# A change to a kernel

A Trainium2 kernel in raw Bass. Each change is traced through the code before it is run; then its result is given, and at the end why.

## The inputs

From the reference program:

~~~python
D_MODEL = 1024
BATCH = 1
SEQ = 128
DEPTH = 1
DEC_BATCH = 1
DEC_SEQ = 256
PAST_LEN = 128
GRID_W = 64
N_HEADS = 8
HEAD_DIM = 64
V_DIM = 2 * HEAD_DIM
AXIS_DIM = HEAD_DIM // 2
ROPE_THETA = 10000.0
N_FOURIER_GROUPS = 4
FOURIER_GROUP = D_MODEL // N_FOURIER_GROUPS
D_FF = 2816
N_EXPERTS = 8
TOP_K = 2
Q_BLOCK = 128
EPS = 1e-6
SUBLN_EPS = 1e-5
N_MOD = 6
LAMBDA_INIT_0 = 0.8 - 0.6 * math.exp(-0.3 * 0)
kernel_name = "hybrid_diffattn_fnet_prefix_diffusion_step"
F32 = jnp.float32
_drawn_inputs = setup_inputs
def setup_inputs(seed: int = 0) -> dict:
    key = jax.random.key(seed)
    ks = iter(jax.random.split(key, 40))
    nrm = lambda shape, s: jax.random.normal(next(ks), shape, F32) * s
    gain = lambda n: 1.0 + 0.02 * jax.random.normal(next(ks), (n,), F32)
    d = D_MODEL
    inv_d = d ** -0.5
    return {
        "x_prompt": nrm((BATCH, SEQ, d), 1.0),
        "x_sample": nrm((DEC_BATCH, DEC_SEQ, d), 1.0),
        "c": nrm((DEC_BATCH, d), 1.0),
        "cache_k_0": nrm((DEC_BATCH, PAST_LEN, N_HEADS, 2 * HEAD_DIM), 1.0),
        "cache_v_0": nrm((DEC_BATCH, PAST_LEN, N_HEADS, V_DIM), 1.0),
        "c_ctx": nrm((d,), 1.0),
        "ada_w_0": nrm((d, N_MOD * d), 0.5 * inv_d),
        "ada_b_0": nrm((N_MOD * d,), 0.02),
        "norm1_g_0": gain(d),
        "norm2_g_0": gain(d),
        "w_qkv_0": nrm((d, 3 * N_HEADS * 2 * HEAD_DIM), inv_d),
        "lambda_q1_0": nrm((HEAD_DIM,), 0.1),
        "lambda_k1_0": nrm((HEAD_DIM,), 0.1),
        "lambda_q2_0": nrm((HEAD_DIM,), 0.1),
        "lambda_k2_0": nrm((HEAD_DIM,), 0.1),
        "subln_g_0": gain(V_DIM),
        "w_o_0": nrm((N_HEADS * V_DIM, d), inv_d),
        "w_gu_0": nrm((d, 2 * D_FF), inv_d),
        "w_down_0": nrm((D_FF, d), D_FF ** -0.5),
        "ada_w_1": nrm((d, N_MOD * d), 0.5 * inv_d),
        "ada_b_1": nrm((N_MOD * d,), 0.02),
        "norm1_g_1": gain(d),
        "norm2_g_1": gain(d),
        "w_fourier_1": nrm((d, d), inv_d),
        "w_router_1": nrm((d, N_EXPERTS), inv_d),
        "w_gu_e_1": nrm((N_EXPERTS, d, 2 * D_FF), inv_d),
        "w_down_e_1": nrm((N_EXPERTS, D_FF, d), D_FF ** -0.5),
        "final_norm_g": gain(d),
    }
def setup_inputs(seed=0):
    import zlib
    import numpy as np
    out = dict(_drawn_inputs(seed))
    spreads = {}
    factors = {'norm1_g_0': 3.117,
     'norm2_g_0': 5.082,
     'lambda_k1_0': 3.571,
     'lambda_q2_0': 3.299,
     'lambda_k2_0': 4.447,
     'subln_g_0': 8.0,
     'norm1_g_1': 52.994,
     'norm2_g_1': 8.987,
     'final_norm_g': 9.599,
     'cache_k_0': 8.0,
     'cache_v_0': 8.0}
    for name, (base, spread) in spreads.items():
        noise = np.random.default_rng([zlib.crc32(name.encode()), seed]).standard_normal(out[name].shape)
        drawn = base * np.exp(spread * noise) if base else spread * noise
        out[name] = __import__('jax').numpy.asarray(drawn.astype(out[name].dtype))
    for name, factor in factors.items():
        out[name] = (out[name] * factor).astype(out[name].dtype)
    return out
~~~

## The kernel

This version passes the check below. Parts that the changes do not touch are left out, as marked.

~~~python
from contextlib import ExitStack
import numpy as np
import concourse.bass as bass
from concourse import mybir
F32 = mybir.dt.float32
F32R = mybir.dt.float32r
I32 = mybir.dt.int32
U32 = mybir.dt.uint32
ALU = mybir.AluOpType
ACT = mybir.ActivationFunctionType
AX = mybir.AxisListType
P = 128
D = 1024
KC = D // P
TILES = 3
TOK = TILES * P
GATE_GROUPS = (1, 2, 4, 5)
# ... lines 18 to 26 left out
SCALE = HD ** -0.5
HALF = 512
UNIT = 2048
RAW = 6
RING = 3
def ffn_units():
    out = []
    for c in range(FFC):
        out += [("gu", c, 0), ("gu", c, 1)]
        if c:
            out.append(("down", c - 1, 0))
    return out + [("down", FFC - 1, 0)]
FFN_UNITS = ffn_units()
NU = len(FFN_UNITS)
QKV_UNITS = [("qkv", n, kh) for n in range(6) for kh in range(2)]
ADA_FROM = len(QKV_UNITS) - KC
# ... lines 43 to 52 stand in the diff
def stream_before_experts():
    s = [("ada", 0, k) for k in range(KC)]
    for i, u in enumerate(QKV_UNITS):
        s.append(u)
        if i >= ADA_FROM:
            s.append(("ada", 1, i - ADA_FROM))
    wo = [("wo", n, kh) for n in range(2) for kh in range(2)]
    for i in range(ITEMS):
        if i in SPLIT_WO_AT:
# ... lines 62 to 68 stand in the diff
SPLIT_AT = [u for u, it in enumerate(STREAM) if it[0] != "ada"]
ADA_AT = [u for u, it in enumerate(STREAM) if it[0] == "ada"]
QKV0, WO0 = 0, len(QKV_UNITS)
FFN0 = WO0 + 4
WF0 = FFN0 + NU
MOE0 = WF0 + 4
MOE_U0 = len(STREAM)
EXTRA = (2 * TOK) // (P + 1)
CHUNKS = ((0, 1024), (1024, 1024), (2048, 768))
NC = len(CHUNKS)
RINGM = 4
AHEAD = 3
LAST = N_EXP - 1
TURN_K = 2
TURN_X_K = 5
def moe_units():
    def gu(e, c):
        return [("gu", e, c, k) for k in range(KC)]
# ... lines 87 to 102 left out
def build(nc, t):
    with ExitStack() as ctx:
# ... lines 105 to 109 left out
        raw = sb("raw", [P, RAW, UNIT])
# ... lines 111 to 121 left out
        wr = sb("wr", [P, KC, N_EXP])
# ... lines 123 to 125 left out
        cond_t = sb("cond_t", [P, 2, KC])
        cond = sb("cond", [P, KC, 32])
        modv = sb("modv", [P, 6, 2, KC, 2])
        mod_a = sb("mod_a", [P, 4, KC, 2])
# ... lines 130 to 185 left out
        def phase_h(s):
            return (sb("h_hi", [P, KC, TOK], F32R, s), sb("h_lo", [P, KC, TOK], F32R, s))
# ... lines 188 to 193 left out
        def dense(s):
            sb("skip_h", [P, 2, KC, TOK], F32, s)
            h32 = sb("h32", [P, KC, TOK], F32, s)
# ... lines 197 to 216 left out
        def zero_tile(s):
            sb("skip_dense", [P, 2 * KC * TOK + KC * TOK + TILES * D + 2 * HALF + 2 * P + 4 * 256 + TILES * D], F32, s)
# ... lines 219 to 234 left out
        def one_or_other(s):
            with ExitStack() as q:
                xe = sb("xe", [P, 2, 2, KC, P], F32R, q)
            with ExitStack() as q:
                more = (sb("x_tok", [P, KC, P], F32, q), sb("x_hT", [P, 2, P], F32, q), sb("x_y", [P, D], F32, q))
            sb("xe_space", [P, 2, 2, KC, P], F32, s)
# ... lines 241 to 260 left out
        raw_loaded = [sem(f"raw_loaded{i}") for i in range(RAW)]
        hi_ready, lo_ready, unit_used, ada_used = map(sem, ("hi_ready", "lo_ready", "unit_used", "ada_used"))
# ... lines 263 to 265 left out
        lane_loaded, gates_ready, gvecs_loaded, xn_last, cnt_ps, x_scaled, cols_ready = map(
            sem, ("lane_loaded", "gates_ready", "gvecs_loaded", "xn_last", "cnt_ps", "x_scaled", "cols_ready"))
# ... lines 268 to 270 left out
        mrow_ready, modT_ps, modv_ready, mod_a_ready = map(
            sem, ("mrow_ready", "modT_ps", "modv_ready", "mod_a_ready"))
        ssq_ready, msq_ready, rstd_ready, xn_ready, xT_ps, h32_ready, h32_upper, hhi_ready, hlo_ready, x_upd = map(
            sem, ("ssq_ready", "msq_ready", "rstd_ready", "xn_ready", "xT_ps", "h32_ready", "h32_upper", "hhi_ready", "hlo_ready", "x_upd"))
# ... lines 275 to 278 left out
        gbc_ps, gbc_sb, proj_acc = map(sem, ("gbc_ps", "gbc_sb", "proj_acc"))
# ... lines 280 to 312 left out
        def slot_view(slot, kind):
# ... lines 314 to 318 left out
            if kind == "ada":
                return s
            return s.rearrange("p (k n) -> p k n", k=4)
        def used_by(kind, e, c):
            return MOE0 + last_of(kind, e, c) + 1
# ... lines 324 to 330 left out
        GATE_BANKS = (7, 3, 4, 5)
        NORMS = ((0, 0, 0, 1, 16), (1, 1, 2, 0, 24), (3, 0, 3, 1, 32), (4, 1, 5, 0, 40))
        @block.sync
        def _(sp):
            def load(slot, kind, a, b, source=None, loaded=raw_loaded):
                dst = slot_view(slot, kind)
                if kind == "ada":
                    src = ada_rows[a // 3][:, b, (a % 3) * UNIT:(a % 3 + 1) * UNIT]
                elif kind == "gu":
                    src = gu_source(source[0], a, b)
                elif kind == "down":
                    src = down_source(source[1], a)
                else:
                    src = w_rows[kind][:, b * 4:b * 4 + 4, a * HALF:a * HALF + HALF]
                if kind == "gu":
                    for g in range(2):
                        sp.dma_start(dst[:, :, g, :], src[:, :, g, :]).then_inc(loaded[slot], 16)
                else:
                    sp.dma_start(dst, src).then_inc(loaded[slot], 16)
            for r, src in enumerate((t["c_ctx"], t["c"].rearrange("b n -> (b n)"))):
                sp.dma_start(cvecs[8 * r:8 * r + 8, :], src.rearrange("(k p) -> k p", p=P)).then_inc(cvecs_loaded, 16)
            for u, (kind, a, b) in enumerate(STREAM):
                if u >= RAW:
                    before = u - RAW
                    if STREAM[before][0] == "ada":
                        sp.wait_ge(ada_used, ADA_AT.index(before) + 1)
                    else:
                        sp.wait_ge(lo_ready, SPLIT_AT.index(before) + 1)
                load(u % RAW, kind, a, b, (t["w_gu_0"], t["w_down_0"]))
                if u == 3:
                    sp.dma_start(x[:, 0, :], t["x_prompt"].rearrange("b p n -> (b p) n")).then_inc(x_loaded, 16)
                    sp.dma_start(x[:, 1:3, :], t["x_sample"].rearrange("b (t p) n -> (b p) t n", p=P)).then_inc(x_loaded, 16)
            for m in range(NM):
                slot = (MOE_U0 + m) % RAW
                sp.wait_ge(lo_ready, MOE0 + m - RAW + 1)
                dst = raw[:, slot, 0:width(m)]
                if MU[m][0] == "gu":
                    dst = dst.rearrange("p (u n) -> p u n", u=2)
                sp.dma_start(dst, moe_source(m)).then_inc(raw_loaded[slot], 16)
            sp.wait_ge(meta_ready, 1)
            blocks = sp.value_load(meta[0:1, EXTRA:EXTRA + 1], min_val=0, max_val=EXTRA)
            sp.wait_ge(lo_ready, MOE0 + NM)
            with sp.If(blocks > 0):
                with sp.Fori(0, EXTRA) as b:
                    e = sp.value_load(meta[0:1, bass.ds(b, 1)], min_val=0, max_val=N_EXP - 1)
                    for m, (kind, c, kh) in enumerate(FFN_UNITS):
                        if m < RING:
                            sp.wait_ge(x_sel, b + 1)
                        else:
                            sp.wait_ge(x_used, NU * b + m - RING + 1)
                        load(m % RING, kind, c, kh, (t["w_gu_e_1"][e], t["w_down_e_1"][e]), x_loaded_w)
            sp.end_ifs()
            sp.wait_ge(ctx_stored, 32)
            sp.wait_ge(y_stored, 48)
        x_unit_loaded, x_slot_total = [], [0] * RING
        for m in range(NU):
            x_slot_total[m % RING] += 32 if FFN_UNITS[m][0] == "gu" else 16
            x_unit_loaded.append(x_slot_total[m % RING])
        per_slot = [0] * RAW
        loaded_at = []
        for u, (kind, a, b) in enumerate(STREAM):
            per_slot[u % RAW] += 32 if kind == "gu" else 16
            loaded_at.append(per_slot[u % RAW])
        moe_loaded = []
        for m in range(NM):
            per_slot[(MOE_U0 + m) % RAW] += 16
            moe_loaded.append(per_slot[(MOE_U0 + m) % RAW])
        def wait_loaded(eng, u):
            eng.wait_ge(raw_loaded[u % RAW], loaded_at[u])
        def wait_moe_loaded(eng, m):
            eng.wait_ge(raw_loaded[(MOE_U0 + m) % RAW], moe_loaded[m])
        @block.gpsimd
        def _(pool):
            def load_bias(g):
                b = t[f"ada_b_{g // 3}"]
                for j in range(4):
                    src = b[(g % 3) * UNIT + j * HALF:(g % 3) * UNIT + (j + 1) * HALF]
                    pool.dma_start(mrow[32 * j:32 * j + 32, g % 2, :],
                                   src.partition_broadcast(32)).then_inc(bias_loaded[g], 16)
            pool.memset(mhalf[:], -0.5).then_inc(const_ready, 1)
            pool.memset(ones[:], 1.0).then_inc(const_ready, 1)
            load_bias(0)
# ... lines 413 to 454 left out
            def norm_pool(n):
                for k in range(TILES):
                    pool.wait_ge(ssq_ready, 3 * n + k + 1)
                    pool.tensor_scalar(msq[:, n, k:k + 1], ssq[:, n, k:k + 1], 1.0 / D, EPS,
                                       ALU.mult, ALU.add).then_inc(msq_ready, 1)
                    pool.wait_ge(msq_ready, 3 * n + k + 1)
                    pool.tensor_tensor(rstd[:, n, k:k + 1], msq[:, n, k:k + 1], mhalf[:, 0:1],
                                       ALU.pow).then_inc(rstd_ready, 1)
            pool.wait_ge(const_ready, 2)
            norm_pool(0)
            load_bias(1)
            for c, name in enumerate(("rope_cos", "rope_sin")):
                pool.dma_start((cos, sin)[c][:], t[name].rearrange("(t p) n -> p t n", p=P)).then_inc(rope_loaded, 16)
            for c, name in enumerate(("cache_k_0", "cache_v_0")):
                pool.dma_start(gbc[:, c, :], t[name].rearrange("b p h d -> (b p) (h d)")).then_inc(cache_loaded, 16)
            pool.dma_start(lane[:], t["lane"]).then_inc(lane_loaded, 16)
            pool.dma_start(dft_ch[:], t["dft_ch"].rearrange("(k p) n -> p k n", p=P)).then_inc(dft_loaded, 16)
            pool.dma_start(dft_p[:], t["dft_p"].rearrange("p (k n) -> p k n", k=2)).then_inc(dft_loaded, 16)
            pool.dma_start(dft_s[:], t["dft_s"].rearrange("(k p) (c n) -> p k c n", p=P, c=2)).then_inc(dft_loaded, 16)
            pool.dma_start(iota[:], t["iota"]).then_inc(route_loaded, 16)
            pool.dma_start(tri[:], t["tri"]).then_inc(route_loaded, 16)
            pool.dma_start(wr[:], t["w_router_1"].rearrange("(k p) n -> p k n", p=P)).then_inc(route_loaded, 16)
            pool.wait_ge(modv_ready, 1)
            load_bias(2)
            pool.wait_ge(qkv_sb, 3 * 3 + 1)
            pool.dma_start(t["k_ctx"], kbuf[:, 0, :]).then_inc(ctx_stored, 16)
# ... lines 481 to 488 stand in the diff
                pool.wait_ge(o_sum, i + 1)
                pool.tensor_scalar(o_msq[:, k, h:h + 1], o_ssq[:, k, h:h + 1], 1.0 / P, SUBLN_EPS,
                                   ALU.mult, ALU.add).then_inc(o_ms, 1)
                pool.wait_ge(o_ms, i + 1)
                pool.tensor_tensor(o_rstd[:, k, h:h + 1], o_msq[:, k, h:h + 1], mhalf[:, 0:1],
                                   ALU.pow).then_inc(o_rs, 1)
# ... lines 495 to 509 stand in the diff
                    pool.wait_ge(xe_ps, 2 * e)
                pool.indirect_dma_start(xg[:], None, rows_dram, bass.IndirectOffsetOnAxis(ap=pick_to[:, e:e + 1], axis=0)
                                        ).then_inc(xg_loaded, 16)
            def send_rows(e):
                pool.wait_ge(y_sb, e + 1)
                if e:
                    pool.wait_ge(y_sent, 16 * e)
                pool.indirect_dma_start(acc_dram, bass.IndirectOffsetOnAxis(ap=send_to[:, e:e + 1], axis=0), y_rows[:],
                                        None, compute_op=ALU.add).then_inc(y_sent, 16)
            pool.wait_ge(idx_first, 1)
            pool.wait_ge(rows_stored, 16 * TILES)
            bring_rows(0)
            pool.wait_ge(idx_ready, 1)
            bring_rows(1)
            further_blocks()
            pool.wait_ge(acc_zeroed, 64)
# ... lines 526 to 540 left out
            norm_pool(4)
        @block.scalar
        def _(act):
# ... lines 544 to 548 left out
            def split_hi(s):
                u = SPLIT_AT[s]
# ... lines 551 to 553 left out
                act.activation(ring_hi[:, s % RING, :], raw[:, u % RAW, :], ACT.Copy).then_inc(hi_ready, 1)
# ... lines 555 to 559 left out
            def norm_rows(n):
# ... lines 561 to 564 left out
                def scaled(k):
                    act.wait_ge(rstd_ready, 3 * n + k + 1)
                    act.activation(xn[:, k, :], x[:, k, :], ACT.Copy, scale=rstd[:, n, k:k + 1]).then_inc(xn_ready, 1)
# ... lines 568 to 572 left out
            def modulate(n, turned, split, behind=1):
                gs, vs = NORMS[n][0:2]
                act.wait_ge(mod_a_ready, n + 1)
                for k in range(TILES):
                    act.wait_ge(xT_ps, 3 * turned + k + 1)
                    for q in range(4, KC):
# ... lines 579 to 592 left out
            def keep_gate(q, j, bank=7):
                act.wait_ge(x_upd, 6 * q) if q else act.wait_ge(o_sb, 24)
                act.wait_ge(gbc_ps, 4 * q + j + 1)
                act.activation(gbc[:, j // 2, (j % 2) * HALF:(j % 2 + 1) * HALF], ps[:, bank, :],
                               ACT.Copy).then_inc(gbc_sb, 1)
# ... lines 598 to 642 left out
            for i in range(ITEMS + 3):
                if 1 <= i <= ITEMS:
                    map_turned(i - 1)
                if i + 1 < ITEMS:
# ... lines 647 to 656 left out
                if i in SPLIT_WO_AT:
                    split_hi(WO0 + SPLIT_WO_AT.index(i))
# ... lines 659 to 665 left out
            for j in range(4):
                keep_gate(0, j)
            for s in range(WO0 + 3, FFN0 + 2):
                split_hi(s)
            act.wait_ge(ctx_stored, 32)
            norm_rows(1)
            modulate(1, 2, 2)
            for s in range(NU + 1):
                if s and FFN_UNITS[s - 1][0] == "gu" and FFN_UNITS[s - 1][2] == 1:
                    c = FFN_UNITS[s - 1][1]
                    act.wait_ge(unit_used, FFN0 + s)
                    if c:
                        act.wait_ge(ffh_ready, 2 * c)
                    for j in range(2):
                        act.activation(tnh[:, j, :], ps[:, 2 * j, 0:TOK], ACT.Tanh, scale=0.5).then_inc(tanh_ready, 1)
                    if c >= 2:
                        act.wait_ge(unit_used, FFN0 + FFN_UNITS.index(("down", c - 2, 0)) + 1)
                    for j in range(2):
                        act.wait_ge(ffh_ready, 2 * c + j + 1)
# ... lines 685 to 692 stand in the diff
            split_hi(WF0 + 1)
            for n in range(0, 12, 2):
                k, g = n // 4, n % 4
                act.wait_ge(dft1_ps, n + 1)
                act.wait_ge(xT_ps, 3 * 3 + 3)
                act.activation(f_cos[:, k, g * 256:(g + 1) * 256], ps[:, n % 6, 0:256], ACT.Copy)
                act.activation(f_sin[:, k, g * 256:(g + 1) * 256], ps[:, n % 6, 256:512], ACT.Copy).then_inc(dft1_act, 1)
            for k in range(KC):
                act.wait_ge(dft2_ps, k + 1)
                act.activation(h_hi[:, k, :], ps[:, k % 6, 0:TOK], ACT.Copy).then_inc(ft_hi, 1)
            split_hi(WF0 + 2)
            for j in range(4):
                keep_gate(2, j)
            split_hi(WF0 + 3)
            def hi(m):
                wait_moe_loaded(act, m)
                w = width(m)
                act.wait_ge(unit_used, MOE0 + max(0, m - RINGM + 1))
                act.activation(ehi[m % RINGM][:, 0:w], raw[:, (MOE_U0 + m) % RAW, 0:w], ACT.Copy).then_inc(hi_ready, 1)
# ... lines 712 to 725 left out
            for j in range(4):
                keep_gate(3, j, GATE_BANKS[j])
            act.wait_ge(selT_ps, 1)
            act.activation(selT[:], ps[:, 2, 0:TOK], ACT.Copy).then_inc(selT_sb, 1)
            def high_xe(e, half, bank):
                act.wait_ge(xe_ps, 2 * e + half + 1)
                act.activation(xe[:, e % 2, 0, 4 * half:4 * half + 4, :],
                               ps[:, bank, :].rearrange("p (k n) -> p k n", k=4), ACT.Copy).then_inc(xe_hi_ready, 1)
# ... lines 734 to 762 left out
            for m in range(NM + 1):
                if m:
                    kind, e, c, n = MU[m - 1]
                    if kind == "gu" and n == KC - 1:
# ... lines 767 to 787 left out
            with act.If(blocks > 0):
                with act.Fori(0, EXTRA) as b:
# ... lines 790 to 794 left out
                    for m, (kind, c, kh) in enumerate(FFN_UNITS):
# ... lines 796 to 818 left out
        def _(dve):
# ... lines 820 to 824 left out
            def split_lo(s):
                u = SPLIT_AT[s]
                dve.wait_ge(hi_ready, s + 1)
                dve.tensor_tensor(ring_lo[:, s % RING, :], raw[:, u % RAW, :],
                                  ring_hi[:, s % RING, :].bitcast(F32), ALU.subtract).then_inc(lo_ready, 1)
# ... lines 830 to 835 left out
            dve.tensor_scalar(cond[:].rearrange("p k (r c) -> p k r c", c=2),
                              cond_t[:].rearrange("p c k -> p k c").unsqueeze(2).to_broadcast([P, KC, 16, 2]),
# ... lines 838 to 848 left out
            def ada_rows_out(g):
                dve.wait_ge(ada_used, KC * (g + 1))
                dve.wait_ge(bias_loaded[g], 64)
                dve.tensor_tensor(mrow[:, g % 2, :], ps[:, 7, :], mrow[:, g % 2, :], ALU.add).then_inc(mrow_ready, 1)
                if g in GATE_GROUPS:
                    n = GATE_GROUPS.index(g)
                    dve.wait_ge(mrow_ready, g + 1)
                    if n == 0:
                        dve.wait_ge(lane_loaded, 16)
                        ins = dve.tensor_scalar(gates[:], mrow[:, g % 2, :], lane[:, g:g + 1], None, ALU.mult)
                    else:
                        dve.wait_ge(gates_ready, n)
                        ins = dve.scalar_tensor_tensor(gates[:], mrow[:, g % 2, :], lane[:, g:g + 1], gates[:],
                                                       ALU.mult, ALU.add)
                    ins.then_inc(gates_ready, 1)
            def ada_cols_out(g):
                dve.wait_ge(modT_ps, g + 1)
                src = ps[:, 7, :].rearrange("p (q j r) -> p q j r", q=4, j=4)
                for c in range(2):
                    ins = dve.tensor_copy(
                        modv[:, g, :, :, c].rearrange("p v (h q) -> p (v h) q", h=2).rearrange("p j q -> p q j"),
                        src[:, :, :, c])
                ins.then_inc(modv_ready, 1)
            def scale_last(n):
                dve.wait_ge(rstd_ready, 3 * n + 3)
                dve.tensor_scalar(xn[:, 2, :], x[:, 2, :], rstd[:, n, 2:3], None, ALU.mult).then_inc(xn_last, 1)
            scale_last(0)
            ada_rows_out(0)
            ada_cols_out(0)
            def low_parts(split):
                def low(k):
                    dve.wait_ge(hhi_ready, 3 * split + k + 1)
                    dve.tensor_tensor(h_lo[:, :, k * P:(k + 1) * P], h32[:, :, k * P:(k + 1) * P],
                                      h_hi[:, :, k * P:(k + 1) * P].bitcast(F32), ALU.subtract).then_inc(hlo_ready, 1)
                return low
            def norm_dve(n, turned, split, meanwhile=None):
                gs, vs, gc, vc, row = NORMS[n]
                dve.wait_ge(modv_ready, max(gs, gc) + 1)
                for c in range(2):
                    ins = dve.scalar_tensor_tensor(mod_a[:, n, :, c], modv[:, gc, vc, :, c], 1.0,
                                                   vecsT[:, row:row + KC], ALU.add, ALU.mult)
# ... lines 890 to 892 left out
                for k in range(TILES):
# ... lines 894 to 906 left out
                    elif k:
# ... lines 908 to 959 left out
            ada_rows_out(1)
            ada_cols_out(1)
            queries_turned(0)
            row_max(0)
            for i in range(ITEMS + 3):
                if i + 1 < ITEMS:
                    row_max(i + 1)
                if i < ITEMS:
# ... lines 968 to 971 left out
                if group is not None:
                    ada_rows_out(group)
                if i % 3 == 0 and i // 3 + 1 < HEADS:
                    queries_turned(i // 3 + 1)
                if group is not None:
                    ada_cols_out(group)
                if i in SPLIT_WO_AT:
                    split_lo(WO0 + SPLIT_WO_AT.index(i))
            for k in range(TILES):
# ... lines 981 to 985 left out
                ins.then_inc(hlo_ready, 1)
            def add_projection(w, n, first):
                for k in range(TILES):
                    if k < 2:
                        dve.wait_ge(proj_acc, 4 * w + 2 * n + k + 1)
                    else:
                        dve.wait_ge(unit_used, first + 2 * n + 2)
                    if n == 0 and k == 0:
                        dve.wait_ge(gbc_sb, 4 * (2 * w + 1))
# ... lines 995 to 997 left out
            split_lo(WO0 + 3)
            add_projection(0, 0, WO0)
            split_lo(FFN0)
            split_lo(FFN0 + 1)
            add_projection(0, 1, WO0)
# ... lines 1003 to 1009 left out
            def add_y(c, n):
# ... lines 1011 to 1013 left out
                else:
                    dve.wait_ge(unit_used, FFN0 + FFN_UNITS.index(("down", c, 0)) + 1)
# ... lines 1016 to 1019 left out
                    dve.wait_ge(y_added, 6 * (c - 1) + n + 1)
                    dve.tensor_tensor(dst, ps[:, 4 + n % 3, :], dst, ALU.add).then_inc(y_added, 1)
            for s in range(NU + 1):
                prev = FFN_UNITS[s - 1] if s else None
                if prev is not None and prev[0] == "gu" and prev[2] == 1:
                    c = prev[1]
                    for j in range(2):
                        dve.wait_ge(tanh_ready, 2 * c + j + 1)
                        if c:
                            dve.wait_ge(fflo_ready, 2 * (c - 1) + j + 1)
                        link(dve.scalar_tensor_tensor(hb[:, j, :], tnh[:, j, :], 1.0, ps[:, 2 * j, 0:TOK],
                                                      ALU.add, ALU.mult))
                        dve.scalar_tensor_tensor(hb[:, j, :], hb[:, j, :], 0.5, ps[:, 2 * j + 1, 0:TOK],
                                                 ALU.mult, ALU.mult).then_inc(ffh_ready, 1)
                    for n in range(6 if c else 0):
                        if n == 3:
                            low_hidden(c)
# ... lines 1037 to 1044 stand in the diff
                dve.tensor_tensor(x[:, k, cols], x[:, k, cols], buf[:, k, cols], ALU.add).then_inc(x_upd, 1)
            dve.wait_ge(gbc_sb, 8)
            for n in range(6):
                add_y(FFC - 1, n)
                dve.wait_ge(y_added, 6 * (FFC - 1) + n + 1)
                add_gated(yacc, n)
            norm_dve(2, 3, None)
            for n in range(1, 12, 2):
                k, g = n // 4, n % 4
                dve.wait_ge(dft1_ps, n + 1)
                dve.tensor_copy(f_cos[:, k, g * 256:(g + 1) * 256], ps[:, n % 6, 0:256])
                dve.tensor_copy(f_sin[:, k, g * 256:(g + 1) * 256], ps[:, n % 6, 256:512]).then_inc(dft1_dve, 1)
            split_lo(WF0)
            split_lo(WF0 + 1)
            for k in range(KC):
# ... lines 1060 to 1066 stand in the diff
            norm_dve(3, 4, None)
            def lo(m):
                w = width(m)
                dve.wait_ge(hi_ready, MOE0 + m + 1)
                dve.tensor_tensor(elo[m % RINGM][:, 0:w], raw[:, (MOE_U0 + m) % RAW, 0:w],
                                  ehi[m % RINGM][:, 0:w].bitcast(F32), ALU.subtract).then_inc(lo_ready, 1)
            for m in range(RING):
                lo(m)
            dve.wait_ge(route_loaded, 48)
            dve.wait_ge(ident_loaded, 16)
            link(dve.tensor_tensor_reduce(o_junk[:], ident[:], iota[:], 1.0, 0.0, ALU.mult, ALU.add, pidx[:]))
            for k in range(TILES):
                dve.tensor_scalar(vals[:, k, :, 0], pidx[:].to_broadcast([P, N_EXP]), float(P * k + 1), None, ALU.add)
            dve.tensor_scalar(empty_to[:], pidx[:].to_broadcast([P, N_EXP]), float(TOK + 1), None, ALU.add)
            dve.wait_ge(logit_ps, 1)
            dve.wait_ge(route_loaded, 48)
            link(dve.tensor_reduce(lmax[:], ps[:, 6, 0:24].rearrange("p (t e) -> p t e", t=TILES), AX.X, ALU.max))
# ... lines 1084 to 1118 left out
            def low_xe(e, half, bank):
                dve.wait_ge(xe_hi_ready, 2 * e + half + 1)
                ks = slice(4 * half, 4 * half + 4)
                dve.tensor_tensor(xe[:, e % 2, 1, ks, :], ps[:, bank, :].rearrange("p (k n) -> p k n", k=4),
# ... lines 1123 to 1163 left out
            for m in range(NM + 1):
                if m:
                    kind, e, c, n = MU[m - 1]
                    if kind == "gu" and n == KC - 1:
# ... lines 1168 to 1182 left out
                if kind == "gu" and (e, c) == (LAST, NC - 1) and n < 6:
                    if n == 0:
                        dve.wait_ge(acc_loaded, 16)
                        dve.wait_ge(gbc_sb, 16)
# ... lines 1187 to 1225 left out
                    dve.wait_ge(x_comb_sb, 6 * b + 6)
            dve.end_ifs()
            dve.wait_ge(final_g_loaded, 16)
            for k in range(TILES):
                dve.wait_ge(rstd_ready, 12 + k + 1)
                dve.scalar_tensor_tensor(acc[:, k, :], x[:, k, :], rstd[:, 4, k:k + 1], final_g,
                                         ALU.mult, ALU.mult).then_inc(y_ready, 1)
        @block.tensor
        def _(pe):
            def mm3(out, l_hi, l_lo, r_hi, r_lo, first, last):
                pe.matmul(out, l_hi, r_hi, start=first, stop=False)
                pe.matmul(out, l_lo, r_hi, start=False, stop=False)
                return pe.matmul(out, l_hi, r_lo, start=False, stop=last)
            def ada_unit(g, k):
                n = KC * g + k
                u = ADA_AT[n]
# ... lines 1242 to 1247 stand in the diff
                ins.then_inc(ada_used, 1)
            def ada_turn(g):
                pe.wait_ge(mrow_ready, g + 1)
                for q in range(4):
                    ins = pe.transpose(ps[:, 7, q * P:(q + 1) * P], mrow[:, g % 2, q * P:(q + 1) * P], ident[:])
                ins.then_inc(modT_ps, 1)
            pe.wait_ge(ident_loaded, 16)
            pe.wait_ge(cvecs_loaded, 2 * 16)
            pe.transpose(ps[:, 6, 0:16], cvecs[:], ident[0:16, 0:16]).then_inc(vecsT_ps, 1)
            pe.wait_ge(cond_ready, 1)
            for k in range(KC):
                ada_unit(0, k)
# ... lines 1260 to 1282 stand in the diff
                          start=True, stop=True).then_inc(gbc_ps, 1)
            turn_normed(0)
            ada_turn(0)
            def project(first, n, kh, s, banks, acc_sem, acc_base, hsem, hbase, after_tile=None):
                pe.wait_ge(lo_ready, first + s + 1)
                slot = (first + s) % RING
                for k in range(TILES):
                    if hsem is not None:
                        pe.wait_ge(hsem, hbase + k + 1)
                    for q in range(4):
                        kc = kh * 4 + q
                        cols = slice(k * P, (k + 1) * P)
                        ins = mm3(ps[:, banks + k, :], h_hi[:, kc, cols], h_lo[:, kc, cols],
                                  ring_hi[:, slot, q * HALF:(q + 1) * HALF], ring_lo[:, slot, q * HALF:(q + 1) * HALF],
                                  kh == 0 and q == 0, kh == 1 and q == 3)
                    if kh == 1 and k < 2:
# ... lines 1299 to 1301 left out
                    if after_tile:
                        after_tile(k)
            for s, (_, n, kh) in enumerate(QKV_UNITS):
                if kh == 0 and n >= 2:
                    pe.wait_ge(qkv_sb, 3 * (n - 1))
                project(QKV0, n, kh, s, (n % 2) * 3, qkv_acc, 2 * n, hlo_ready if s == 0 else None, 0)
                if s >= ADA_FROM:
                    ada_unit(1, s - ADA_FROM)
# ... lines 1310 to 1355 left out
            ada_turn(1)
            turn_heads(0)
            scores(0)
            scores(1)
            for i in range(ITEMS + 2):
                if 1 <= i <= ITEMS:
                    turn_map(i - 1)
                if i + 2 < ITEMS:
                    scores(i + 2)
                if ada_complete(i) is not None:
                    ada_turn(ada_complete(i))
                if i % 3 == 0 and i // 3 + 1 < HEADS:
                    turn_heads(i // 3 + 1)
                for g, k in ada_at(i):
                    ada_unit(g, k)
                if i >= 2:
# ... lines 1372 to 1384 stand in the diff
                if part is h_lo:
                    pe.wait_ge(hlo_ready, 9)
                for q in range(4):
                    for b in range(4):
                        w = q * HALF + (b % 2) * 256 + (b // 2) * P
                        for weight in weights:
                            ins = pe.matmul(ps[:, b, 0:TOK], weight[:, FFN0 % RING, w:w + P], part[:, q, :],
                                            start=(q == 0 and part is h_hi and weight is ring_hi), stop=False)
            ins.then_inc(unit_used, 1)
            for s, (kind, c, kh) in enumerate(FFN_UNITS):
                if s == 0:
                    continue
                pe.wait_ge(lo_ready, FFN0 + s + 1)
                slot = (FFN0 + s) % RING
                if kind == "gu":
                    if kh == 0 and c:
# ... lines 1401 to 1403 left out
                            w = q * HALF + (b % 2) * 256 + (b // 2) * P
                            cols = slice(w, w + P)
                            kc = kh * 4 + q
                            ins = mm3(ps[:, b, 0:TOK], ring_hi[:, slot, cols], ring_lo[:, slot, cols],
                                      h_hi[:, kc, :], h_lo[:, kc, :], kh == 0 and q == 0, kh == 1 and q == 3)
                else:
                    pe.wait_ge(fflo_ready, 2 * c + 2)
                    for n in range(6):
                        k, half = n // 2, n % 2
                        if 6 * c + n >= 3:
                            pe.wait_ge(y_added, 6 * c + n - 2)
                        for j in range(2):
                            cols = slice(k * P, (k + 1) * P)
                            w = slice(j * D + half * HALF, j * D + (half + 1) * HALF)
                            ins = mm3(ps[:, 4 + n % 3, :], ff_hi[:, c % 2, j, cols], ff_lo[:, c % 2, j, cols],
                                      ring_hi[:, slot, w], ring_lo[:, slot, w], j == 0, j == 1)
# ... lines 1420 to 1428 stand in the diff
            for n in range(12):
                k, g = n // 4, n % 4
                if n >= 6:
                    pe.wait_ge(dft1_act if n % 2 == 0 else dft1_dve, (n - 6) // 2 + 1)
                for q in range(2):
# ... lines 1434 to 1439 stand in the diff
                cols = slice(q * P, (q + 1) * P)
                if q >= 6:
                    pe.wait_ge(ft_lo, q - 5)
                pe.matmul(ps[:, q % 6, 0:P], f_cos[:, 0, cols], dft_p[:, 0, :], start=True, stop=False)
                pe.matmul(ps[:, q % 6, 0:P], f_sin[:, 0, cols], dft_p[:, 1, :], start=False, stop=True)
                for k in range(2):
                    pe.matmul(ps[:, q % 6, P:TOK], f_cos[:, 1 + k, cols], dft_s[:, k, 0, :], start=(k == 0), stop=False)
# ... lines 1447 to 1455 stand in the diff
                pe.wait_ge(h32_ready, 9 + k + 1)
                pe.wait_ge(h32_upper, 9 + k + 1)
                for q in range(KC):
                    ins = pe.matmul(ps[:, 6, k * N_EXP:(k + 1) * N_EXP], h32[:, q, k * P:(k + 1) * P], wr[:, q, :],
                                    start=(q == 0), stop=(q == KC - 1))
            ins.then_inc(logit_ps, 1)
            def turn_back(n):
                for q in range(4):
                    ins = pe.transpose(ps[:, n, q * P:(q + 1) * P],
                                       h32[:, 4 * (n % 2) + q, (n // 2) * P:(n // 2 + 1) * P], ident[:])
                ins.then_inc(tokT_ps, 1)
            for n in range(4):
                turn_back(n)
            pe.wait_ge(mask_ready, 1)
            pe.wait_ge(const_ready, 2)
            for k in range(TILES):
# ... lines 1472 to 1478 left out
            spread_gate(3, 0, GATE_BANKS[0])
# ... lines 1480 to 1518 left out
            for j in range(1, 4):
                spread_gate(3, j, GATE_BANKS[j])
# ... lines 1521 to 1525 left out
            pe.wait_ge(gbc_sb, 16)
            pe.wait_ge(cnt_ready, 1)
            pe.wait_ge(idx_ready, 1)
            for m in range(NM):
                kind, e, c, n = MU[m]
                before = (e, c - 1) if c else (e - 1, NC - 1)
                if kind == "gu":
# ... lines 1533 to 1536 left out
                    if n == TURN_K and NC * e + c:
                        if c == 2 or (c == 1 and e):
                            pe.wait_ge(eh_lo_ready, 2 * (NC * e + c - 1))
                        elif c == 0:
                            pe.wait_ge(xe_lo_ready, 2 * e + 2)
                        turn_hidden(*before)
# ... lines 1543 to 1545 left out
                    pe.wait_ge(lo_ready, MOE0 + m + 1)
                    hw = CHUNKS[c][1] // 2
                    for b in range(4):
                        w = slice(b * hw, (b + 1) * hw)
                        ins = mm3(ps[:, b, 0:hw], xe[:, e % 2, 0, n, :], xe[:, e % 2, 1, n, :],
                                  ehi[m % RINGM][:, w], elo[m % RINGM][:, w], n == 0, n == KC - 1)
                else:
# ... lines 1553 to 1560 left out
                    pe.wait_ge(lo_ready, MOE0 + m + 1)
# ... lines 1562 to 1575 left out
            with pe.If(blocks > 0):
                with pe.Fori(0, EXTRA) as b:
# ... lines 1578 to 1586 left out
                    for q in range(KC):
# ... lines 1588 to 1596 left out
                    for m, (kind, c, kh) in enumerate(FFN_UNITS):
# ... lines 1598 to 1671 left out
~~~

## The check

Each version is built for the chip and then run in the instruction-level simulator with its race detector on. The run must end, and the outputs must be finite and agree with the reference within bounds. A version can fail by a data race, a semaphore race, a deadlock, NaN or inf, wrong values, a read of memory that it has not written, or a refusal by the build. The simulator fills memory that was never written with NaN and refuses most reads of bytes that still belong to an earlier tile.

## Change 1, to the kernel above

~~~diff
--- before.py
+++ after.py
@@ -43,10 +43,10 @@
 ITEMS = HEADS * TILES
 SPLIT_WO_AT = (17, 19, 21)
 def ada_at(item):
-    if not 0 <= item < ITEMS:
+    if not 0 <= item < ITEMS or item % TILES:
         return []
-    first = item * 4 // 3 + (item % 3 > 0)
-    return [(2 + m // KC, m % KC) for m in range(first, first + (2 if item % 3 == 0 else 1))]
+    first = 2 * (item // TILES)
+    return [(2 + m // KC, m % KC) for m in range(first, first + 2)]
 def ada_complete(item):
     before = ada_at(item - 1)
     return before[-1][0] if before and before[-1][1] == KC - 1 else None
@@ -62,7 +62,8 @@
             s.append(wo[SPLIT_WO_AT.index(i)])
         s += [("ada", g, k) for g, k in ada_at(i)]
     s += wo[len(SPLIT_WO_AT):]
-    s += FFN_UNITS
+    s += FFN_UNITS[:2] + [("ada", 4, k) for k in range(KC)] + FFN_UNITS[2:]
+    s += [("ada", 5, k) for k in range(KC)]
     s += [("wf", n, kh) for n in range(2) for kh in range(2)]
     return s
 STREAM = stream_before_experts()
@@ -481,8 +482,8 @@
             pool.wait_ge(qkv_sb, 3 * 5 + 1)
             pool.dma_start(t["v_ctx"], v[:, 0, :]).then_inc(ctx_stored, 16)
             for i in range(ITEMS):
-                if i in (1, 4, 10):
-                    g = 3 + (1, 4, 10).index(i)
+                if i in (1, 13):
+                    g = 3 + (1, 13).index(i)
                     pool.wait_ge(modv_ready, g - 1)
                     load_bias(g)
                 h, k = i // TILES, i % TILES
@@ -495,15 +496,17 @@
                 pool.wait_ge(o_rs, i + 1)
                 rows = obuf[:, k, h * P:(h + 1) * P]
                 pool.tensor_scalar(rows, rows, o_rstd[:, k, h:h + 1], None, ALU.mult).then_inc(on_ready, 1)
+            pool.wait_ge(modv_ready, 4)
+            load_bias(5)
             norm_pool(1)
             pool.wait_ge(fflo_ready, 2 * FFC)
             pool.memset(zeros[:], 0.0).then_inc(zero_ready, 1)
             pool.wait_ge(zero_ready, 1)
             for k in range(4):
                 pool.dma_start(acc_dram[k * P:(k + 1) * P, :], zeros[:]).then_inc(acc_zeroed, 16)
+            norm_pool(2)
             pool.wait_ge(modv_ready, 6)
             pool.dma_start(final_g, t["final_norm_g"].partition_broadcast(P)).then_inc(final_g_loaded, 16)
-            norm_pool(2)
             norm_pool(3)
             def bring_rows(e):
                 if e:
@@ -685,8 +688,8 @@
                         act.activation(ff_hi[:, c % 2, j, :], hb[:, j, :], ACT.Copy).then_inc(ffhi_ready, 1)
                 if s + 2 < NU:
                     split_hi(FFN0 + s + 2)
-                if 2 <= s < 6:
-                    keep_gate(1, s - 2)
+                if 3 <= s < 7:
+                    keep_gate(1, s - 3)
             norm_rows(2)
             modulate(2, 3, None)
             split_hi(WF0)
@@ -1037,8 +1040,11 @@
                         add_y(c - 1, n)
                     if c == 0:
                         low_hidden(c)
+                        ada_cols_out(4)
                 if s + 2 < NU:
                     split_lo(FFN0 + s + 2)
+                if s == 0:
+                    ada_rows_out(4)
             def add_gated(buf, n):
                 k, cols = n // 2, slice((n % 2) * HALF, (n % 2 + 1) * HALF)
                 link(dve.tensor_tensor(buf[:, k, cols], buf[:, k, cols], gbc[:, COND[k], cols], ALU.mult))
@@ -1060,7 +1066,9 @@
                 dve.wait_ge(ft_hi, k + 1)
                 dve.tensor_tensor(h_lo[:, k, :], ps[:, k % 6, 0:TOK], h_hi[:, k, :].bitcast(F32),
                                   ALU.subtract).then_inc(ft_lo, 1)
+            ada_rows_out(5)
             split_lo(WF0 + 2)
+            ada_cols_out(5)
             split_lo(WF0 + 3)
             add_projection(1, 0, WF0)
             add_projection(1, 1, WF0)
@@ -1242,6 +1250,8 @@
                 wait_loaded(pe, u)
                 if k == 0 and g:
                     pe.wait_ge(modv_ready, g)
+                if k == 0 and g >= 4:
+                    pe.wait_ge(gbc_sb, 4 * (g - 3))
                 for j in range(4):
                     ins = pe.matmul(ps[32 * j:32 * j + 32, 7, :], cond[:, k, :],
                                     raw[:, u % RAW, j * HALF:(j + 1) * HALF], start=(k == 0), stop=(k == KC - 1))
@@ -1260,23 +1270,28 @@
                 if k == 2:
                     pe.wait_ge(gvecs_loaded, 5 * 16)
                     pe.transpose(ps[:, 6, 16:49], gvecs[:], ident[0:33, 0:33]).then_inc(vecsT_ps, 1)
-            def turn_rows(wait):
+            def turn_rows(wait, between=None):
                 for k in range(TILES):
+                    if between:
+                        between(k)
                     wait(k)
                     for q in range(KC):
                         ins = pe.transpose(ps[:, 2 * k + q // 4, (q % 4) * P:(q % 4 + 1) * P],
                                            xn[:, k, q * P:(q + 1) * P], ident[:])
                     ins.then_inc(xT_ps, 1)
-            def turn_normed(n):
-                turn_rows(lambda k: pe.wait_ge(xn_ready, 2 * n + k + 1) if k < 2 else pe.wait_ge(xn_last, n + 1))
+            def turn_normed(n, between=None):
+                turn_rows(lambda k: pe.wait_ge(xn_ready, 2 * n + k + 1) if k < 2 else pe.wait_ge(xn_last, n + 1),
+                          between)
             def spread_gate(q, j, bank=7):
                 layer, second = q // 2, q % 2
                 g = 3 * layer + 1 + second
-                pe.wait_ge(gates_ready, GATE_GROUPS.index(g) + 1)
-                if bank == 7 and (q or j):
+                pe.wait_ge(gates_ready, (2, 3, 4, 4)[q])
+                if bank == 7 and j:
                     pe.wait_ge(gbc_sb, 4 * q + j)
+                elif bank == 7 and q < 3:
+                    pe.wait_ge(modv_ready, 4 + q)
                 elif bank == 7:
-                    pe.wait_ge(modv_ready, 6)
+                    pe.wait_ge(gbc_sb, 4 * q)
                 c, half = j // 2, j % 2
                 row = 32 * (2 * second + half) + 2 * g + c
                 pe.matmul(ps[:, bank, :], ident[:, row:row + 1].to_broadcast([P, P]), gates[:],
@@ -1372,13 +1387,15 @@
                     values(i - 2)
             turn_rows(lambda k: pe.wait_ge(on_ready, ITEMS - TILES + k + 1))
             spread_gate(0, 0)
-            def projection(first, w, hsem, hbase):
+            def projection(first, w, hsem, hbase, after_tile):
                 for s in range(4):
                     n, kh = s // 2, s % 2
                     project(first, n, kh, s, 3 * n, proj_acc, 4 * w + 2 * n, hsem if s == 0 else None, hbase,
-                            None if s else (lambda k: spread_gate(2 * w, k + 1)))
-            projection(WO0, 0, hlo_ready, 3)
-            turn_normed(1)
+                            lambda k: after_tile(s, k))
+            projection(WO0, 0, hlo_ready, 3, lambda s, k: None if s else spread_gate(0, k + 1))
+            turn_normed(1, lambda k: ada_unit(4, k) if k < 2 else None)
+            for k in range(2, KC):
+                ada_unit(4, k)
             pe.wait_ge(hhi_ready, 9)
             pe.wait_ge(lo_ready, FFN0 + 1)
             for part, weights in ((h_hi, (ring_hi, ring_lo)), (h_lo, (ring_hi,))):
@@ -1420,9 +1437,16 @@
                         if n < 5:
                             ins.then_inc(y_ps, 1)
                 ins.then_inc(unit_used, 1)
-                if 1 <= s < 5:
-                    spread_gate(1, s - 1)
-            turn_normed(2)
+                if s == 1:
+                    ada_turn(4)
+                if 2 <= s < 6:
+                    spread_gate(1, s - 2)
+            def fill(k):
+                for a in range((0, 1, 3)[k], (1, 3, 3)[k]):
+                    ada_unit(5, a)
+            turn_normed(2, fill)
+            for k in range(3, 6):
+                ada_unit(5, k)
             pe.wait_ge(h32_ready, 9)
             pe.wait_ge(h32_upper, 9)
             pe.wait_ge(dft_loaded, 48)
@@ -1434,6 +1458,7 @@
                     ins = pe.matmul(ps[:, n % 6, :], h32[:, 2 * g + q, k * P:(k + 1) * P], dft_ch[:, q, :],
                                     start=(q == 0), stop=(q == 1))
                 ins.then_inc(dft1_ps, 1)
+            ada_unit(5, 6)
             pe.wait_ge(dft1_act, 6)
             pe.wait_ge(dft1_dve, 6)
             for q in range(KC):
@@ -1447,9 +1472,14 @@
                     ins = pe.matmul(ps[:, q % 6, P:TOK], f_sin[:, 1 + k, cols], dft_s[:, k, 1, :],
                                     start=False, stop=(k == 1))
                 ins.then_inc(dft2_ps, 1)
+            ada_unit(5, 7)
             pe.wait_ge(ft_lo, KC)
-            spread_gate(2, 0)
-            projection(WF0, 1, None, 0)
+            def turn_and_spread(s, k):
+                if (s, k) == (0, 0):
+                    ada_turn(5)
+                elif 1 <= 3 * s + k < 5:
+                    spread_gate(2, 3 * s + k - 1)
+            projection(WF0, 1, None, 0, turn_and_spread)
             turn_normed(3)
             pe.wait_ge(route_loaded, 48)
             for k in range(TILES):
~~~

### Trace

1. The hunks in order.
- `ada_at`: two units on every third item, so the item loop now carries only groups 2 and 3.
- `stream_before_experts`: group 4 goes after `FFN_UNITS[:2]`, group 5 between the last FFN unit and the four `wf` units. This moves `raw` slots and `raw_loaded` totals.
- Pool: bias 4 at item 13, bias 5 after the items (`mrow`); `norm_pool(2)` comes before the `final_g` load.
- ACT: `keep_gate(1, ·)` at s = 3..6.
- DVE: rows and columns of groups 4 and 5 move (bank 7, `mrow`, `gates`, `modv`).
- PE `ada_unit`: a new `gbc_sb` wait. `turn_rows`/`turn_normed`: a `between` hook. `spread_gate`: new `gates_ready`, `modv_ready` and `gbc_sb` waits.
- PE: `projection` takes a callback; units of groups 4 and 5, their turns and the spreads are placed anew (bank 7).

2. Item loop. `ada_at(0)` gives (2,0),(2,1); `ada_at(9)` gives (2,6),(2,7); `ada_at(12)` gives (3,0),(3,1); `ada_at(21)` gives (3,6),(3,7). `ada_complete` is therefore 2 at item 10 and 3 at item 22. Both items lie inside PE's `range(ITEMS + 2)` and DVE's `range(ITEMS + 3)`. The total stays at 48 units.

3. Bias buffers. Does bias 4 overwrite `mrow[:, 0, :]` while group 2 is in use? `pool.wait_ge(modv_ready, g - 1)` is 3 for g = 4, and the third increment follows the `modT_ps` 3 wait, hence the turn of group 2. Bias 5 waits for 4, the same for group 3 in `mrow[:, 1, :]`.

4. Group 4 loads. Let wo3 sit at stream position w. Then gu0 is w+1, gu1 is w+2, ada(4,0) is w+3. The units six places before ada(4,0)..ada(4,7) are wo2, ada(3,6), ada(3,7), wo3, gu0, gu1, ada(4,0), ada(4,1). Could PE wait in `ada_unit(4, 5)` for a split that needs PE? DVE runs `split_lo(FFN0 + 1)` before `add_projection(0, 1, WO0)`, and the ring slot it needs belongs to wo2, which PE has already projected. There is no cycle. `FFN_UNITS[2]` at w+11 replaces ada(4,2), used before PE enters the FFN.

5. Bank 7 and `gates` around group 4. `pe.wait_ge(gbc_sb, 4 * (g - 3))` is 4 for g = 4, so ACT has read all of gate 0. DVE reads bank 7 after `ada_used` 40, `ada_turn(4)` writes it after `mrow_ready` 5, and `spread_gate(1, 0)` waits for `modv_ready` 5. DVE's write of `gates` follows `ada_used` 40; PE matmuls complete in program order, as the Trainium skill's TensorE page says, so the spreads of gate 0 have read it. `spread_gate(1, ·)` waits for `gates_ready` 3. These accesses are ordered.

6. Does the s shift hang? PE ends s = 2 with `spread_gate(1, 0)`, giving `gbc_ps` 5. ACT at s = 3 runs `split_hi(FFN0 + 5)` and then `keep_gate(1, 0)`, giving `gbc_sb` 5, which PE needs after its unit s = 3. For s = 4, `unit_used` rises before PE blocks in `spread_gate(1, 2)`, so ACT and DVE finish chunk 1 meanwhile. The last pair is PE s = 5 with ACT s = 6. The chain advances.

7. Group 5 on PE, DVE and ACT. `ada_unit(5, 0)` waits for `modv_ready` 5 and `gbc_sb` 8, both reached in the FFN. `fill` issues units 0, then 1 and 2, then none; 3..5 follow; 6 comes after the twelve channel DFT groups, 7 after the sequence DFT. In `turn_and_spread`, (0,0) turns group 5 and (0,1),(0,2),(1,0),(1,1) spread gate 2. `split_hi(WF0 + 2)` precedes the keeps, so DVE reaches `ada_cols_out(5)`, and `spread_gate(2, 0)` gets its `modv_ready` 6.

8. Loads of group 5 in `raw`. With NU = 33, ada(5,0)..(5,5) replace the last six FFN units; ada(5,6) replaces ada(5,0), ada(5,7) replaces ada(5,1). The `wf` units replace ada(5,2)..(5,5), each through `sp.wait_ge(ada_used, ADA_AT.index(before) + 1)`; for wf3 that is 46. All correct.

9. Which units do the first expert loads replace? The stream now ends ada(5,6), ada(5,7), wf0, wf1, wf2, wf3. With `slot = (MOE_U0 + m) % RAW`, m = 0 lands on ada(5,6) and m = 1 on ada(5,7). The guard is `sp.wait_ge(lo_ready, MOE0 + m - RAW + 1)`, which counts only split units. With FFN0 = 16 and WF0 = 49, MOE0 is 53, so the waits are 48 and 49: the last two FFN units, which used to hold those slots. SP already waited for 49 before loading ada(5,5), so both waits pass at once. m = 2 waits for 50, wf0, which is right.

10. Does anything else order m = 0 after the read by `ada_unit(5, 6)`? SP's latest relevant wait is `ada_used` 46, for wf3, met when PE finishes `ada_unit(5, 5)`. PE must then pass `h32_ready` 9 and twelve DFT groups before `ada_unit(5, 6)`, which gives 47. `ada_unit(5, 7)` comes after `dft2`. Nothing on SP waits for 47 or 48 before m = 0 and m = 1. So `sp.dma_start(dst, moe_source(m))` writes columns 0..1023 of a slot that PE has still to read through `raw[:, u % RAW, j * HALF:(j + 1) * HALF]`, j = 0 and 1 among them.

11. The write is also unordered with the earlier DMA filling the same slot: SP never waits for that load, and the Trainium skill's DMA page says two DMAs are not ordered by queue. Both add 16 to one `raw_loaded[slot]`, so PE's `wait_loaded` could be met by mixed increments. That is a semaphore race alongside, with the same cause. If nothing stopped the run, group 5 would be computed from expert weights.

12. Remaining places. `final_g` now waits for a later `modv_ready` 6; where it lies is left out. `norm_pool(2)` ahead of that wait spares a cycle, because DVE reaches group 5 only after norm 2. `spread_gate(3, 0)` uses bank 7 after `gbc_sb` 12, gate 2 fully read. `gates_ready` 4 is complete there.

13. Weighing. Steps 2 to 8 close. Steps 9 and 10 leave two DMA writes into `raw` slots with no wait for their pending matmul reads, on every schedule. The overlapping bytes make a data race the likeliest first report; the shared `raw_loaded` makes a semaphore race the alternative, and wrong values would only follow. The forecast is a data race.

Verdict before the run: it fails with a data race (chance of passing: 4 in 100).

### Result

The version failed with a data race.

~~~text
RaceCondition: Single-core race (core 0)
WRITE(raw) without proper synchronization with prior op WRITE(raw) that updates raw_loaded5 to 336, but this WRITE only waited on raw_loaded5 >= 320. Both are SDMA packets (numbered per (queue, engine) ring, over the whole run, in the order their producers registered them): prior is packets on HWDGE queue of SP (qSPDynamicHW) engines 0,1,2,3,4,5,6,7,8,9,10,11,12,13,14,15 (#121 on engine 0); current is packets on HWDGE queue of SP (qSPDynamicHW) engines 0,1,2,3,4,5,6,7,8,9,10,11,12,13,14,15 (#127 on engine 0): same ring (engine 0), but no packet from #121 up to (not including) #127 carries DMB  [cut]
Prior Instruction I-263 :  SP DMACopy wait:S[ada_used]>=41 out=[dt.float32@raw_set+10240:[[12288, 128], [1, 2048]]] in=[dt.float32@in_ada_w_1_set+4722688:[[6144, 128], [1, 2048]]] queue=qSPDynamicHW mode=Copy oob_is_err=True cce_op=AluOpType.bypass single_packet=False ant_dge_precooked=True  update:S[raw_loaded5]+=16
Current Instruction I-275 :  SP DMACopy wait:S[lo_ready]>=48 out=[dt.float32@raw_set+10240:[[12288, 128], [1024, 2], [1, 1024]]] in=[dt.float32@in_w_gu_e_1_set:[[2816, 256], [1, 1], [1, 1024]]] queue=qSPDynamicHW mode=Copy oob_is_err=True cce_op=AluOpType.bypass single_packet=False ant_dge_precooked=False  update:S[raw_loaded5]+=16
~~~

## Trying a fix

Steps 9 to 11 found this. `raw_loaded5` at 336 comes from I-263, filling the slot for ada(5,6). I-275, m = 0, waited only for `lo_ready` 48; its counted 320 is too low. The message is cut after "carries DMB". The guards need `ada_used` 47 and 48.

~~~diff
--- before.py
+++ after.py
@@ -364,5 +364,8 @@
             for m in range(NM):
                 slot = (MOE_U0 + m) % RAW
-                sp.wait_ge(lo_ready, MOE0 + m - RAW + 1)
+                if m < RAW and STREAM[MOE_U0 + m - RAW][0] == "ada":
+                    sp.wait_ge(ada_used, ADA_AT.index(MOE_U0 + m - RAW) + 1)
+                else:
+                    sp.wait_ge(lo_ready, MOE0 + m - RAW + 1)
                 dst = raw[:, slot, 0:width(m)]
                 if MU[m][0] == "gu":
~~~

PE counts `ada_used` 47 and 48 only after its own `raw_loaded` waits and slot reads, so both expert writes follow the fills and the matmuls. Both counts come before the `wf` projection and need no expert unit, so no cycle arises. From m = 2 on, `lo_ready` stays right. What remains is a second fault hidden by the first, for example around `mrow` or `final_g`, whose place is not printed. A pass is likely. Chance of passing: 88 in 100.

The patched version passed the check.

The run confirms that the two `ada_used` waits close the race and that they cause no deadlock in the simulator; the patched version was not run on a chip. The patch cures the fault. The first two expert loads can no longer start before PE has finished `ada_unit(5, 6)` and `ada_unit(5, 7)`. The printed loads show no second place with this slip.

## Why change 1 failed

The deciding rule is that a write after an earlier write is not ordered within one ring, and nothing is ordered across engines. It comes from the Trainium skill's DMA page, which has a later DMA wait on the earlier one's completion semaphore. In the earlier kernel the last six stream units were all split units, so `lo_ready` counted the right ones.

A chip could be harmed: the expert weights could land before `ada_unit(5, 6)` reads the slot, since that call stands behind the DFT groups.

The trace in hindsight. The forecast of a data race was right. Step 9 decided it, and step 11 named the reported pair of writes; step 10's pair with PE's read is real but not the one reported. Step 10 is false in "columns 0..1023": a chunk 0 gu unit has four blocks of hw = 512, so 2048 columns, and I-275 writes 2 x 1024; all four j are hit. Step 11 goes too far in "group 5 would be computed from expert weights": at most the units k = 6 and 7 are exposed, and they read expert weights if the loads land first. The semaphore race of step 11 is not reported for the patched version, because the same waits close it. That pass also settles, in the simulator, the doubts closed in steps 3 to 8. Step 12 left open where `final_g` lies, which is in left-out lines; its wait for `modv_ready` 6 is printed in the diff.

To carry over. When a change reorders a stream that feeds a ring of slots, recompute for every later loader which unit it replaces, and check that some wait before the load comes after that unit's fill and last read; a count of another kind of unit does not show this by itself. Here the loader after the stream still counted splits for slots that had come to hold unsplit units.
